# A change to a kernel

A Trainium2 kernel in raw Bass. Each change is traced through the code before it is run; then its result is given, and at the end why.

## The inputs

From the reference program:

~~~python
D_MODEL = 1024
BATCH = 1
SEQ = 512
DEPTH = 1
MEM_LEN = 256
FOX_HEADS = 8
FOX_HEAD_DIM = 64
DSA_HEADS = 8
DSA_HEAD_DIM = 64
IDX_HEADS = 8
IDX_DIM = 64
MEM_HEADS = 4
MEM_HEAD_DIM = 128
BRANCH_WIDTH = 512
N_BRANCHES = 3
D_FF = 2816
ROPE_THETA = 10000.0
Q_BLOCK = 128
TOPK_MAX = 256
EPS = 1e-6
SPLIT_SIZES = (
    BRANCH_WIDTH, BRANCH_WIDTH, BRANCH_WIDTH,
    FOX_HEADS,
    BRANCH_WIDTH, DSA_HEAD_DIM, DSA_HEAD_DIM,
    IDX_HEADS * IDX_DIM, IDX_DIM, IDX_HEADS,
    BRANCH_WIDTH,
    N_BRANCHES * D_MODEL,
)
SPLIT_POINTS = tuple(int(v) for v in np.cumsum(SPLIT_SIZES)[:-1])
D_IN = int(sum(SPLIT_SIZES))
HEAD_DIM = 64
N_HEADS_A = 8
N_KV_A = 2
N_HEADS_B = 8
N_KV_B = 2
WIDTH_A = N_HEADS_A * HEAD_DIM
WIDTH_B = N_HEADS_B * HEAD_DIM
MIX_WIDTH = WIDTH_A + WIDTH_B
WINDOW = 128
GRID_W = 64
D_FF_2 = ((8 * D_MODEL + 3 * 256 - 1) // (3 * 256)) * 256
IN_COLS = (N_HEADS_A + 2 * N_KV_A + N_HEADS_B + 2 * N_KV_B) * HEAD_DIM
def setup_inputs(seed=0):
    out = dict(first_inputs(seed))
    for name, value in second_inputs(seed + 1).items():
        if name != "x":
            out[name + "_2"] = value
    return out
def setup_inputs(seed=0):
    import zlib
    import numpy as np
    out = dict(_drawn_inputs(seed))
    spreads = {}
    factors = {'ffn1_norm': 3.6,
     'mix_norm': 3.261,
     'mem_norm': 8.0,
     'fox_q_norm': 8.0,
     'fox_k_norm': 8.0,
     'dsa_q_norm': 8.0,
     'dsa_k_norm': 8.0,
     'mem_q_norm': 8.0,
     'mem_k_norm': 8.0,
     'ffn2_norm': 5.041,
     'sink_b_2': 64.0,
     'norm_mix_pre_2': 7.77,
     'q_norm_a_2': 8.0,
     'k_norm_a_2': 8.0,
     'group_norm_a_2': 8.0,
     'group_norm_b_2': 8.0,
     'norm_mix_post_2': 8.0,
     'norm_ffn_pre_2': 8.0,
     'norm_ffn_post_2': 8.0}
    for name, (base, spread) in spreads.items():
        noise = np.random.default_rng([zlib.crc32(name.encode()), seed]).standard_normal(out[name].shape)
        drawn = base * np.exp(spread * noise) if base else spread * noise
        out[name] = __import__('jax').numpy.asarray(drawn.astype(out[name].dtype))
    for name, factor in factors.items():
        out[name] = (out[name] * factor).astype(out[name].dtype)
    return out
~~~

## The kernel

This version passes the check below. Parts that the changes do not touch are left out, as marked.

~~~python
from contextlib import ExitStack
import concourse.bass as bass
from concourse import mybir
ALU = mybir.AluOpType
ACT = mybir.ActivationFunctionType
AX = mybir.AxisListType
F32 = mybir.dt.float32
F32R = mybir.dt.float32r
I32 = mybir.dt.int32
P = 128
D = 1024
S = 512
MEM = 256
FF = 2816
HD = 64
KC = D // P
FT = FF // P
TT = S // P
# ... lines 19 to 26 left out
HEADS = 8
# ... lines 28 to 55 left out
SPL = 2
def two_blocks(nc, t, out):
    ctx = ExitStack()
    with ctx:
        def sem(name):
            return ctx.enter_context(nc.semaphore(name))
        top = [(nc.sbuf_base + 63) // 64 * 64]
        def at(name, shape, addr, dt=F32):
            return nc.alloc_sbuf_tensor_at(name, shape, dt, offset=addr)
# ... lines 65 to 88 left out
        sink = place("sink", [P, HEADS])
        sink_now = place("sink_now", [P, 8])
        best8 = place("best8", [P, TT, 8])
        work_at = top[0]
# ... lines 93 to 99 stand in the diff
        rot = const[:, C_ROT:C_ROT + P]
        base = top[0]
        u_at = base
        u_hi = at("u_hi", [P, KC, S], u_at, F32R)
        u_lo = at("u_lo", [P, KC, S], u_at + 16384, F32R)
# ... lines 105 to 114 left out
        oT = at("oT", [P, 12, S], o_at)
# ... lines 116 to 118 left out
        dq = at("dq", [P, 4, S], x_at + 8192)
# ... lines 120 to 146 left out
        dst, e_at = staging("d_", u_at, TT, 3 * HD)
# ... lines 148 to 152 left out
        o2T = at("o2T", [P, KC, S], a_at)
# ... lines 154 to 171 left out
        bank = [ctx.enter_context(nc.psum_tensor(f"bank{i}", [P, S], F32)) for i in range(8)]
        raw_loaded = [sem(f"raw_loaded{i}") for i in range(RAW)]
        c_stored = sem("c_stored")
        part_loaded = sem("part_loaded")
        hi_done = sem("hi_done")
        split_ready = sem("split_ready")
        unit_done = sem("unit_done")
        ld_const, ld_gain, ld_x, ld_pos, ld_mem, ld_tab, ld_sink, ld_c = (
            sem(n) for n in ("ld_const", "ld_gain", "ld_x", "ld_pos", "ld_mem", "ld_tab", "ld_sink",
                             "ld_c"))
        stored = [sem("stored0"), sem("stored1")]
        gain_zero, gain_t, gain_ready, const_r, xt_done, x_ready, trig, trig_a = (
            sem(n) for n in ("gain_zero", "gain_t", "gain_ready", "const_r", "xt_done", "x_ready", "trig",
                             "trig_a"))
        n_sq, n_acc, n_std, n_rec, n_t, n_hi, n_lo = (
            sem("n_" + n) for n in ("sq", "acc", "std", "rec", "t", "hi", "lo"))
        f_silu, f_prod, f_hi, f_lo, f_out = (sem("f_" + n) for n in ("silu", "prod", "hi", "lo", "out"))
        h_sq, h_raw, h_sum, h_std, h_rec, h_out = (
            sem("h_" + n) for n in ("sq", "raw", "sum", "std", "rec", "out"))
# ... lines 191 to 198 stand in the diff
            sem(n) for n in ("ix_s", "ix_relu", "ix_acc", "tk_max", "tk_rep", "tk_mask"))
        g_sig, o_split_hi, o_split, b_mul, b_add, b_hi, b_lo, res = (
            sem(n) for n in ("g_sig", "o_split_hi", "o_split", "b_mul", "b_add", "b_hi", "b_lo", "res"))
        mt_done, m_ready, ot_done, o_ready_a, o_ready_b = (
            sem(n) for n in ("mt_done", "m_ready", "ot_done", "o_ready_a", "o_ready_b"))
        block = ctx.enter_context(nc.Block())
        def cols(w, a, n=P):
            return w.rearrange("(c p) n -> p c n", p=P)[:, :, bass.ds(a, n)]
# ... lines 207 to 209 left out
        def _(sp):
# ... lines 211 to 224 left out
            def halves(u, slot, w, one, two, n):
                dst = raw_as(slot, KC)
# ... lines 227 to 230 left out
                first = value(16 * (part_count(u) + 1))
# ... lines 232 to 236 left out
            def ffn(u0, gate, up, down):
# ... lines 238 to 247 left out
                def rows(j, k):
# ... lines 249 to 304 left out
        def _(pool):
# ... lines 306 to 311 left out
            def split(u, i, k):
                first = isinstance(u, int) and u < SPL
# ... lines 314 to 320 left out
                pool.tensor_scalar(w_hi[:, s, :], raw[:, k, :], 1.0, 1.0, ALU.mult, ALU.mult).then_inc(hi_done, 1)
# ... lines 322 to 331 left out
        N_F1, N_MIX, N_MEM, N_F2, N_PRE, N_GRP, N_POST, N_FPRE, N_FPOST = range(9)
        SPLITS = {N_F1: 0, N_MIX: 1, N_MEM: 2, N_F2: 3, N_PRE: 4, N_GRP: 5, N_FPRE: 6}
        H_PREP, H_MEM, H_FOX, H_B2 = 0, 1, 9, 21
        R_PREP, R_MEM, R_FOX, R_B2 = 0, 2, 6, 10
        RR_PREP, RR_MEM, RR_B2 = 0, 2, 6
# ... lines 337 to 343 stand in the diff
            return 0, qt + 1
        def window(qt):
# ... lines 346 to 350 left out
        def q_blocks(keys, kb):
            q = [i for i in range(TT) if keys(i)[0] <= kb < keys(i)[1]]
            return q[0], q[-1] + 1
        def pair(st, keys, q=None, extra=None, extra_t=None, sinks=None):
            r = (slice(0, HD), slice(HD, P))
            return [{"st": st, "keys": keys, "q": q or (st["qh"], st["ql"]), "rows": r[e], "den": r[1 - e],
                     "v": slice(e * HD, e * HD + P), "e": e, "extra": extra, "extra_t": extra_t,
                     "sink": sinks + e if sinks is not None else None} for e in range(2)]
        def steps_of(heads):
            steps = []
            n = 0
            for h, job in enumerate(heads):
                nk = job["keys"](TT - 1)[1]
                for kb in range(nk):
                    steps.append((h, kb, kb, len(steps), n))
                    n += 1
# ... lines 367 to 372 stand in the diff
            return [(ident_r[:], masks_r[:, 0, :], qt * P, (qt + 1) * P),
                    (c_q[:, e, qt * P:(qt + 1) * P], c_k[:, e, lo * P:hi * P], 0, (hi - lo) * P)]
        def fox_extra_t(e, kb, q0, q1):
            return [(c_k[:, e, kb * P:(kb + 1) * P], c_q[:, e, q0 * P:q1 * P], 0, (q1 - q0) * P),
                    (masks_r[:, 0, :], ident_r[:], 0, P)]
        def dsa_extra(e, qt, lo, hi):
# ... lines 379 to 381 left out
        def dsa_extra_t(e, kb, q0, q1):
# ... lines 383 to 392 left out
        def band_t(e, kb, q0, q1):
            m = []
            if kb > q0:
                m.append((masks_r[:, 1, :], ident_r[:], 0, P))
            if kb < q1 - 1:
                m.append((masks_r[:, 2, :], ident_r[:], (kb + 1 - q0) * P, (kb + 2 - q0) * P))
            return m
# ... lines 400 to 406 stand in the diff
            b2_heads += pair(bst, window, q=q2[2 * k + 1], extra=lambda *a, k=k: band(q2[2 * k + 1][0], *a),
                             extra_t=band_t, sinks=2 * k)
        S_BANKS, T_BANKS, O_BANKS, DEN_BANK = (0, 1), (2, 3, 4), (6, 7), 5
        PV_LAG = 2
        @block.tensor
        def _(pe):
            def unit_mm(u, outs, rhs_hi, rhs_lo, n=S, per=None, before=None):
                slot = per[0] if per else 0
                pe.wait_ge(split_ready, u + 1)
                for c in range(KC):
# ... lines 417 to 422 left out
                    last = pe.matmul(outs[:, 0:n], wl, rhs_hi[:, c, :], start=False, stop=(c == KC - 1))
                last.then_inc(unit_done, 1)
# ... lines 425 to 437 left out
            def ffn(fi, u0, ni):
# ... lines 439 to 452 left out
                def down(j, slot, start, stop):
                    pe.wait_ge(split_ready, d0 + j + 1)
                    pe.wait_ge(f_lo, fi * FT + j + 1)
                    for m in (4, 5, 6, 7, 0, 1, 2, 3):
# ... lines 457 to 462 left out
                        last = pe.matmul(bank[m][:], wl, hid_hi[:, j, :], start=False, stop=stop)
                    last.then_inc(unit_done, 1)
# ... lines 465 to 476 left out
            def values(i_raw, b, src, n=TT):
                pe.wait_ge(v_raw, i_raw + 1)
                for kb in range(n):
# ... lines 480 to 486 stand in the diff
                    n = h * TT + qt
                    lo, hi = job["keys"](qt)
                    o = bank[S_BANKS[n % 2]]
                    if n >= 2:
                        pe.wait_ge(a_max, s0 + n - 1)
                    r, q, k = job["rows"], slice(qt * P, (qt + 1) * P), slice(lo * P, hi * P)
                    sums = [(job["q"][0][r, q], job["st"]["kh"][r, k], 0, (hi - lo) * P)]
                    if job["extra"]:
                        sums += job["extra"](job["e"], qt, lo, hi)
                    for i, (lhs, rhs, c0, c1) in enumerate(sums):
                        last = pe.matmul(o[:, c0:c1], lhs, rhs, start=i == 0, stop=i == len(sums) - 1)
                    last.then_inc(a_s, 1)
                def scores_t(h, i, kb, t):
                    job = heads[h]
# ... lines 501 to 503 left out
                    if t >= 3:
                        pe.wait_ge(a_e, t0 + t - 2)
# ... lines 506 to 517 left out
                def values_mm(h, i, kb, b):
                    job = heads[h]
# ... lines 520 to 524 left out
                    if kb == 0 and h >= 2:
                        pe.wait_ge(a_o, h0 + h - 1)
                    pe.wait_ge(a_pl, b0 + b + 1)
                    slot = b % nk
                    ph, pl = st["ph"][:, slot, c], st["pl"][:, slot, c]
# ... lines 530 to 535 left out
                    last = pe.matmul(o[:, c], vl, ph, start=False, stop=kb == nk - 1 and not ragged_last)
                    if ragged_last:
                        last = pe.matmul(o[:], zero_r[:], st["kh"][:], start=False, stop=True)
                    if job["den"] is None:
                        pe.matmul(bank[DEN_BANK][:], ones_r[:], ph, start=kb == 0, stop=False)
                        last = pe.matmul(bank[DEN_BANK][:], ones_r[:], pl, start=False, stop=kb == nk - 1)
                    last.then_inc(a_pv, 1)
                for qt in range(TT):
# ... lines 544 to 551 stand in the diff
                for h, i, kb, t, b in steps[-PV_LAG:]:
                    if kb is not None:
                        values_mm(h, i, kb, b)
# ... lines 555 to 559 left out
            for c in range(KC):
                for i in range(TT):
                    last = pe.transpose(bank[c][:, i * P:(i + 1) * P], x_tok[:, i, c * P:(c + 1) * P], ident)
                last.then_inc(xt_done, 1)
# ... lines 564 to 574 left out
            for i in range(TT):
                last = pe.transpose(bank[5][:, i * HD:(i + 1) * HD], W[7][0:HD, i * P:(i + 1) * P], ident[0:HD, 0:HD])
# ... lines 577 to 583 left out
            for c in range(KC):
                for i in range(MT):
                    last = pe.transpose(bank[c][:, i * P:(i + 1) * P], m_tok[:, i, c * P:(c + 1) * P], ident)
                last.then_inc(mt_done, 1)
# ... lines 588 to 590 left out
            def mem_head(i, first):
                u = U_MEM + 4 * i
                if not first:
                    pe.wait_ge(a_o, i)
                panel(u, 0, 2, U)
                unit_mm(u + 1, bank[3], m_hi, m_lo, n=MEM, per=(1,), before=norm_wait(N_MEM) if first else None)
# ... lines 597 to 601 left out
                pe.wait_ge(h_std, H_MEM + 2 * i + 1)
                pe.wait_ge(r_raw, RR_MEM + i + 1)
# ... lines 604 to 610 stand in the diff
            def fox_pair(i, first):
                u = U_FOX + 4 * i
                pe.wait_ge(a_o, A_FOX[3] + 2 * i)
# ... lines 614 to 621 left out
                pe.wait_ge(h_out, H_FOX + 3 * i + 3)
                rotate(6, W[5])
# ... lines 624 to 630 stand in the diff
            pe.wait_ge(a_o, A_DSA[3])
            pe.wait_ge(s_lo, S_IDX + 1)
            def index_pair(i, first):
                pe.wait_ge(s_lo, S_IDX + 2 + i)
                for k in range(6):
                    e, qt = k // 3, 1 + k % 3
                    n = (qt + 1) * P
                    r = slice(e * HD, (e + 1) * HD)
# ... lines 639 to 644 left out
                    pe.matmul(b, ist["ql"][r, q], ist["kh"][r, 0:n], start=False, stop=True).then_inc(ix_s, 1)
# ... lines 646 to 648 left out
            def gates(i, first):
                for k in range(4):
                    if not first:
# ... lines 652 to 654 left out
            with pe.Fori(1, 6) as i:
                gates(i, False)
            pe.wait_ge(ix_relu, 24)
            pe.wait_ge(g_sig, 24)
# ... lines 659 to 668 stand in the diff
                for kk in range(6):
                    k = 6 * it + kk
                    n = kk % 3
                    slot = kk % SPL
                    if not first or kk >= 3:
                        pe.wait_ge(b_mul, 2 * k - 4)
                    pe.wait_ge(split_ready, U_BR + k + 1)
                    for half in range(2):
                        o = bank[2 * n + half][:]
                        for c in range(4):
# ... lines 679 to 682 left out
                            last = pe.matmul(o, w_lo[:, slot, a:a + P], o_hi[:, oc, :], start=False, stop=(c == 3))
                    last.then_inc(unit_done, 1)
# ... lines 685 to 702 left out
            def key_head(i, first):
# ... lines 704 to 731 left out
                rotate(7, rtmp[:, 7, :])
                pe.wait_ge(r_raw, rr + 3)
# ... lines 734 to 740 stand in the diff
            pe.wait_ge(a_o, A_B2[3] + 16)
            norm_sum(N_GRP, groups=2)
            pe.wait_ge(n_std, N_GRP + 2)
            w_out(U_WO2, U, 8, norm_wait(N_GRP))
# ... lines 745 to 754 left out
            for i in range(TT):
# ... lines 756 to 758 left out
                for half in range(2):
                    for c in range(4):
                        last = pe.transpose(bank[2 * (i % 2) + half][:, c * P:(c + 1) * P],
# ... lines 762 to 764 left out
        def _(act):
            def copy(out_, in_, s, **kw):
                act.activation(out_, in_, ACT.Copy, **kw).then_inc(s, 1)
            def squares(ni, src, ready, n=S):
                for c in range(KC):
                    ready(c)
                    if ni * KC + c >= 2:
                        act.wait_ge(n_acc, ni * KC + c - 1)
                    act.activation(W[c % 2][:, 0:n], src[:, c, :], ACT.Square).then_inc(n_sq, 1)
# ... lines 774 to 781 left out
            def ffn(fi, u0):
# ... lines 783 to 787 left out
                def high(f, k):
                    act.wait_ge(f_prod, fi * FT + f + 1)
                    act.activation(hid_hi[:, f, :], W[8 + k], ACT.Copy).then_inc(f_hi, 1)
# ... lines 791 to 798 left out
            def head_square(i, u, b, sq, rw, n=S):
                act.wait_ge(unit_done, u + 1)
                act.activation(sq[:, 0:n], bank[b][:, 0:n], ACT.Square).then_inc(h_sq, 1)
                copy(rw[:, 0:n], bank[b][:, 0:n], h_raw)
            def head_std(i, b, sq, width, n=S):
                act.wait_ge(h_sum, i + 1)
                act.activation(sq[:, 0:n], bank[b][:, 0:n], ACT.Sqrt, scale=1.0 / width, bias=EPS).then_inc(h_std, 1)
            def raw_copy(u, b, dst):
                act.wait_ge(unit_done, u + 1)
                copy(dst, bank[b][:], r_raw)
# ... lines 809 to 824 stand in the diff
                    if b >= nk:
                        act.wait_ge(a_pv, b0 + b - nk + 1)
                    act.activation(job["st"]["ph"][:, b % nk, c], o[:, 0:(q1 - q0) * P], ACT.Exp)
# ... lines 828 to 833 stand in the diff
                    last = act.activation(st["vh"][:, :, 2 * e * HD:(2 * e + 1) * HD],
                                          bank[b][:].rearrange("p (k n) -> p k n", k=TT)[:, :, e * HD:(e + 1) * HD],
                                          ACT.Copy)
                last.then_inc(s_hi, 1)
# ... lines 838 to 879 left out
            act.activation(iw_tok[:], bank[5][:, 0:TT * HD].rearrange("p (i n) -> p i n", i=TT)[:, :, 32:32 + HEADS],
                           ACT.Copy, scale=float(HEADS ** -0.5 * HD ** -0.5)).then_inc(iw_ready, 1)
            act.wait_ge(fg, 3)
            act.activation(W[9][0:HEADS], W[9][0:HEADS], ACT.Exp).then_inc(fg_a, 1)
            act.wait_ge(fg_a, 1)
            act.activation(W[9][0:HEADS], W[9][0:HEADS], ACT.Ln, bias=1.0).then_inc(fg_a, 1)
            for c in range(KC):
                act.wait_ge(mt_done, c + 1)
                copy(mT[:, c, :], bank[c][:, 0:MEM], m_ready)
# ... lines 889 to 891 left out
            squares(N_MEM, mT, lambda c: act.wait_ge(m_ready, c + 1), MEM)
            norm_std(N_MEM, MEM)
            norm_hi(N_MEM, m_hi, MEM)
            act.wait_ge(n_lo, (N_MEM + 1) * KC)
            def mem_head(i, first):
                u, h = U_MEM + 4 * i, H_MEM + 2 * i
                head_square(h, u, 2, W[0], W[1])
                head_square(h + 1, u + 1, 3, W[2], W[3], MEM)
                head_std(h, 6, W[0], P)
                value_copy(u + 2, 4, W[4], MEM)
                head_std(h + 1, 7, W[2], P, MEM)
                raw_copy(u + 3, 5, W[5])
                act.wait_ge(h_out, h + 1)
                copy(mst["qh"][:], W[1], s_hi)
                act.wait_ge(h_out, h + 2)
# ... lines 907 to 913 stand in the diff
            def fox_pair(i, first):
                u, h = U_FOX + 4 * i, H_FOX + 3 * i
                if first:
                    act.wait_ge(c_one, 2)
                    act.wait_ge(c_stored, 32)
                for dst_, r in ((c_q, 0), (c_k, 2)):
                    act.dma_start(dst_[r:r + 2, :, :].bitcast(F32), c_dram[:, bass.ds(2 * i, 2), :]).then_inc(ld_c, 16)
                head_square(h, u, 2, W[0], W[1])
                head_square(h + 1, u + 1, 3, W[2], W[3])
                head_std(h, 6, W[0], HD)
                value_copy(u + 2, 4, W[6])
                head_std(h + 1, 7, W[2], HD)
                head_square(h + 2, u + 3, 5, W[4], W[5])
                act.wait_ge(h_out, h + 1)
                copy(fst["qh"][:], W[1], s_hi)
                act.wait_ge(h_out, h + 2)
# ... lines 930 to 936 stand in the diff
            act.wait_ge(a_o, A_DSA[3])
            copy(ist["kh"][:], ik[:], s_hi)
            def index_pair(i, first):
                if not first:
                    act.wait_ge(ix_s, 6 * i)
                copy(ist["qh"][:], iq[:, i, :], s_hi)
                for k in range(6):
                    n = (2 + k % 3) * P
                    act.wait_ge(ix_s, 6 * i + k + 1)
                    if not first or k >= 2:
                        act.wait_ge(ix_acc, 6 * i + k - 1)
                    act.activation(W[k % 2][:, 0:n], bank[k % 2][:, 0:n], ACT.Relu).then_inc(ix_relu, 1)
            index_pair(0, True)
            with act.Fori(1, 4) as i:
                index_pair(i, False)
            act.wait_ge(ix_s, 24)
            with act.Fori(0, 6) as i:
                for k in range(4):
                    act.wait_ge(unit_done, U_GATE + 4 * i + k + 1)
# ... lines 956 to 966 stand in the diff
            with act.Fori(0, 4) as i:
                for k in range(2):
                    m = 2 * i + k
                    act.wait_ge(b_add, 4 * i + 3 + k)
                    act.activation(mix_hi[:, m, :], W[3 * k], ACT.Copy).then_inc(b_hi, 1)
            squares(N_F2, hT, lambda c: act.wait_ge(res, c + 1))
# ... lines 973 to 976 left out
            squares(N_PRE, hT, f_here(1))
# ... lines 978 to 980 left out
            act.wait_ge(n_lo, (N_PRE + 1) * KC)
            def key_head(i, first):
                u = U_B2 + 8 * i
                h, r, s, vt = H_B2 + 3 * i, R_B2 + 6 * i, S_B2 + 8 * i, VT_B2 + 2 * i
                head_square(h, u, 2, W[0], W[1])
                value_copy(u + 1, 3, W[2])
                head_std(h, 6, W[0], HD)
                raw_copy(u + 2, 4, W[3])
                value_high(vt, 0, ast)
                value_copy(u + 3, 5, W[4])
# ... lines 991 to 997 left out
                for k in range(6):
                    act.wait_ge(r_out, r + k + 1)
# ... lines 1000 to 1011 stand in the diff
            squares(N_POST, mo, lambda c: act.wait_ge(res, KC + c + 1))
            norm_std(N_POST)
            squares(N_FPRE, hT, lambda c: act.wait_ge(x_ready, KC + c + 1))
# ... lines 1015 to 1017 left out
            squares(N_FPOST, fT, f_here(2))
# ... lines 1019 to 1025 left out
        def _(dve):
            def norm_recip(ni, std_no, n=S, groups=1, rec_no=None):
                for g in range(groups):
                    dve.wait_ge(n_std, std_no + g + 1)
                    dve.reciprocal(W[2 + g][:, 0:n], W[2 + g][:, 0:n]).then_inc(n_rec, 1)
            def norm_split(ni, std_no, src, g0, hi, lo, n=S, groups=1):
                norm_recip(ni, std_no, n, groups)
                per = KC // groups
                def low(c):
                    dve.wait_ge(n_hi, SPLITS[ni] * KC + c + 1)
                    dve.tensor_tensor(lo[:, c, :], W[4 + c % 2][:, 0:n], hi[:, c, :].bitcast(F32),
                                      ALU.subtract).then_inc(n_lo, 1)
# ... lines 1038 to 1066 left out
            def half_residual(m):
                dve.scalar_tensor_tensor(out=hT[:, m, :], in0=bank[m][:], scalar=0.5, in1=hT[:, m, :],
                                         op0=ALU.mult, op1=ALU.add).then_inc(f_out, 1)
            def head_norm(i, sq, rw, g, n=S):
                dve.wait_ge(h_std, i + 1)
                dve.reciprocal(sq[:, 0:n], sq[:, 0:n]).then_inc(h_rec, 1)
                dve.wait_ge(h_rec, i + 1)
                dve.scalar_tensor_tensor(out=rw[:, 0:n], in0=rw[:, 0:n], scalar=gain[:, g:g + 1], in1=sq[:, 0:n],
                                         op0=ALU.mult, op1=ALU.mult).then_inc(h_out, 1)
            def rope(j, src, b, cos, sin, tmp, dst_):
                dve.tensor_tensor(dst_, src, cos, ALU.mult).then_inc(r_cos, 1)
                if not isinstance(j, int) or j:
                    dve.wait_ge(r_out, j)
                dve.wait_ge(r_rot, j + 1)
                dve.tensor_tensor(tmp, bank[b][:], sin, ALU.mult).then_inc(r_sin, 1)
                dve.wait_ge(r_cos, j + 1)
                dve.wait_ge(r_sin, j + 1)
                dve.tensor_tensor(dst_, dst_, tmp, ALU.add).then_inc(r_out, 1)
            def low(i, dst_, src, hi):
# ... lines 1086 to 1092 stand in the diff
                    lo, hi = heads[h]["keys"](qt)
                    n = h * TT + qt
                    dve.wait_ge(a_s, s0 + n + 1)
                    dve.tensor_reduce(rowmax[:, h % 2, qt:qt + 1], bank[S_BANKS[n % 2]][:, 0:(hi - lo) * P], AX.X,
                                      ALU.max, negate=h not in sunk).then_inc(a_max, 1)
                def diagonal(h):
                    dve.wait_ge(a_max, s0 + TT * (h + 1))
                    neg = rowmax
                    if h in sunk:
                        neg = negmax
# ... lines 1103 to 1109 stand in the diff
                    last.then_inc(a_shift, 1)
                def low_part(h, i, kb, t, b):
                    job = heads[h]
                    nk = job["keys"](TT - 1)[1]
                    q0, q1 = q_blocks(job["keys"], kb)
                    c = slice(q0 * P, q1 * P)
# ... lines 1116 to 1151 stand in the diff
                    c = slice(2 * e * HD, (2 * e + 1) * HD)
                    last = dve.tensor_tensor(st["vl"][:, :, c],
                                             bank[b][:].rearrange("p (k n) -> p k n", k=TT)[:, :, e * HD:(e + 1) * HD],
                                             st["vh"][:, :, c].bitcast(F32), ALU.subtract)
                last.then_inc(s_lo, 1)
# ... lines 1157 to 1159 left out
            def norm_add(ni, std_no, src, g0, x0):
                norm_recip(ni, std_no)
                dve.wait_ge(n_rec, std_no + 1)
                def add(c):
                    dve.wait_ge(n_t, ni * KC + c + 1)
                    dve.tensor_tensor(hT[:, c, :], hT[:, c, :], W[4 + c % 2], ALU.add).then_inc(x_ready, 1)
                for c in range(KC):
                    if c >= 2:
                        dve.wait_ge(x_ready, x0 + c - 1)
                    dve.scalar_tensor_tensor(out=W[4 + c % 2], in0=src[:, c, :], scalar=gain[:, g0 + c:g0 + c + 1],
                                             in1=W[2], op0=ALU.mult, op1=ALU.mult).then_inc(n_t, 1)
# ... lines 1171 to 1182 left out
            for g, scale in ((G_FQ, HD ** -0.5), (G_DQ, HD ** -0.5), (G_QA, HD ** -0.5), (G_MQ, P ** -0.5)):
                last = dve.tensor_scalar(gain[:, g:g + 1], bank[7][:, g:g + 1], float(scale), None, ALU.mult)
# ... lines 1185 to 1234 left out
            dve.tensor_tensor_scan(e, W[6][0:HEADS], z, 0.0, ALU.mult, ALU.add).then_inc(fg, 1)
# ... lines 1236 to 1240 left out
            def mem_head(i):
                h, s = H_MEM + 2 * i, S_MEM + 3 * i
                head_norm(h, W[0], W[1], G_MQ)
                head_norm(h + 1, W[2], W[3], G_MK, MEM)
                low(s, mst["ql"][:], W[1], mst["qh"][:])
# ... lines 1246 to 1252 stand in the diff
            dve.memset(c_q[:].bitcast(F32), -1.0).then_inc(c_one, 1)
            dve.memset(c_k[:].bitcast(F32), 1.0).then_inc(c_one, 1)
            def fox_pair(i):
# ... lines 1256 to 1258 left out
                low(s, fst["ql"][:], W[1], fst["qh"][:])
                low(s + 1, fst["kl"][:], W[3], fst["kh"][:])
                value_low(s + 2, fst, 1)
# ... lines 1262 to 1268 stand in the diff
            def index_pair(i, first):
                low(S_IDX + 1 + i, ist["ql"][:], iq[:, i, :], ist["qh"][:])
                for k in range(6):
                    e, qt = k // 3, 1 + k % 3
                    n = (qt + 1) * P
                    sc, weight = score[:, qt, 0:n], iw_tok[:, qt, bass.ds(2 * i + e, 1)]
                    dve.wait_ge(ix_relu, 6 * i + k + 1)
                    if first and e == 0:
                        dve.tensor_scalar(sc, W[k % 2][:, 0:n], weight, None, ALU.mult).then_inc(ix_acc, 1)
                    else:
                        dve.wait_ge(ix_acc, 6 * i + k - 2)
                        dve.scalar_tensor_tensor(out=sc, in0=W[k % 2][:, 0:n], scalar=weight, in1=sc,
                                                 op0=ALU.mult, op1=ALU.add).then_inc(ix_acc, 1)
# ... lines 1282 to 1284 left out
            dve.wait_ge(ix_acc, 24)
            for qt in range(1, TT):
                d = score[:, qt, qt * P:(qt + 1) * P]
                dve.tensor_tensor(d, d, const[:, C_CAUSAL:C_CAUSAL + P], ALU.add).then_inc(tk_rep, 1)
            dve.wait_ge(tk_rep, TT - 1)
            found = dve.alloc_register("found")
            with dve.Fori(0, TOP_ROUNDS) as r:
                for qt in range(1, TT):
                    dve.max(best8[:, qt, :], score[:, qt, 0:(qt + 1) * P]).then_inc(tk_max, 1)
                for qt in range(1, TT):
                    sc = score[:, qt, 0:(qt + 1) * P]
                    dve.reg_mov(found, (TT - 1) * r + qt)
                    dve.wait_ge(ix_acc, 24)
# ... lines 1298 to 1300 left out
            for qt in range(1, TT):
                dve.tensor_scalar(topmask[:, qt, 0:(qt + 1) * P], score[:, qt, 0:(qt + 1) * P], TAKEN / 2, NEG,
                                  ALU.is_gt, ALU.mult).then_inc(tk_mask, 1)
# ... lines 1304 to 1312 stand in the diff
                dve.tensor_tensor(o_lo[:, c, :], oT[:, c, :], o_hi[:, c, :].bitcast(F32), ALU.subtract).then_inc(o_split, 1)
            def mixed(mp, first):
                if not first:
                    dve.wait_ge(b_lo, 2 * mp)
                for n in range(3):
                    dve.wait_ge(unit_done, U_BR + 3 * mp + n + 1)
                    for half in range(2):
                        dve.tensor_tensor(W[3 * half + n], bank[2 * n + half][:], sig[:, KC * n + 2 * mp + half, :],
                                          ALU.mult).then_inc(b_mul, 1)
                for half in range(2):
                    dve.wait_ge(b_mul, 6 * mp + 5 + half)
                    dve.tensor_tensor(W[3 * half], W[3 * half], W[3 * half + 1], ALU.add).then_inc(b_add, 1)
                for half in range(2):
                    dve.wait_ge(b_add, 4 * mp + 1 + half)
                    dve.tensor_tensor(W[3 * half], W[3 * half], W[3 * half + 2], ALU.add).then_inc(b_add, 1)
# ... lines 1328 to 1343 left out
            def key_head(i):
# ... lines 1345 to 1365 left out
                for k in range(6):
                    hi, lo = ((ast["kh"], ast["kl"]), (bst["kh"], bst["kl"]), *q2)[k]
                    dve.wait_ge(s_hi, s + 3 + k)
                    if k in (3, 5):
                        dve.scalar_tensor_tensor(out=lo[:], in0=rtmp[:, k, :], scalar=float(HD ** -0.5),
                                                 in1=hi[:].bitcast(F32), op0=ALU.mult, op1=ALU.subtract).then_inc(s_lo, 1)
# ... lines 1372 to 1379 stand in the diff
            for m in range(KC):
                dve.wait_ge(unit_done, U_WO2 + m + 1)
# ... lines 1382 to 1440 left out
~~~

## The check

Each version is built for the chip and then run in the instruction-level simulator with its race detector on. The run must end, and the outputs must be finite and agree with the reference within bounds. A version can fail by a data race, a semaphore race, a deadlock, NaN or inf, wrong values, a read of memory that it has not written, or a refusal by the build. The simulator fills memory that was never written with NaN and refuses most reads of bytes that still belong to an earlier tile.

## Change 1, to the kernel above

~~~diff
--- before.py
+++ after.py
@@ -93,7 +93,8 @@
         work = place("work", [P, 10, S])
         W = [work[:, i, :] for i in range(10)]
         shift = at("shift", [P, 2, S], work_at + 5 * 2048, F32R)
-        inverse, sink_e, prob = W[4], W[2:4], W[7:10]
+        q_second = (at("q_second_h", [P, S], work_at + 2048, F32R), at("q_second_l", [P, S], work_at + 3 * 2048, F32R))
+        den, sink_e, inverse, prob = W[0], W[2], W[4], W[7:10]
         ident = const[:, C_ID:C_ID + P]
         ones = const[:, C_ONE:C_ONE + P]
         blk64 = const[:, C_BLK:C_BLK + P]
@@ -191,8 +192,8 @@
         r_raw, r_rot, r_cos, r_sin, r_out = (sem("r_" + n) for n in ("raw", "rot", "cos", "sin", "out"))
         s_hi, s_lo = sem("s_hi"), sem("s_lo")
         v_raw, v_t = sem("v_raw"), sem("v_t")
-        a_s, a_max, a_neg, a_shift, a_t, a_e, a_pl, a_pv, a_den, a_rec, a_o, a_sink = (
-            sem("a_" + n) for n in ("s", "max", "neg", "shift", "t", "e", "pl", "pv", "den", "rec", "o", "sink"))
+        a_s, a_max, a_neg, a_shift, a_t, a_e, a_pl, a_pv, a_o, a_den, a_rec, a_out, a_sink = (
+            sem("a_" + n) for n in ("s", "max", "neg", "shift", "t", "e", "pl", "pv", "o", "den", "rec", "out", "sink"))
         iw_t, iw_ready, fg, fg_a, c_ready, c_one = (
             sem(n) for n in ("iw_t", "iw_ready", "fg", "fg_a", "c_ready", "c_one"))
         ix_s, ix_relu, ix_acc, tk_max, tk_rep, tk_mask = (
@@ -337,7 +338,7 @@
         S_MEM, S_FOX, S_IDX, S_DSA, S_B2 = 0, 12, 24, 29, 35
         VR_PREP, VR_MEM, VR_FOX, VR_B2 = 0, 1, 5, 9
         VT_MEM, VT_FOX, VT_DSA, VT_B2 = 0, 4, 8, 9
-        A_MEM, A_FOX, A_DSA, A_B2 = (0, 0, 0, 0), (16, 8, 8, 4), (48, 40, 40, 12), (80, 72, 72, 20)
+        A_MEM, A_FOX, A_DSA, A_B2 = (0, 0, 0, 0, 0), (16, 8, 8, 4, 4), (48, 40, 40, 12, 8), (80, 72, 72, 20, 12)
         def done_before(base, per, i):
             return tuple(a + b * i for a, b in zip(base, per))
         def causal(qt):
@@ -367,6 +368,8 @@
                 if job["sink"] is not None:
                     steps.append((h, nk, None, len(steps), n))
             return steps
+        def last_step(steps, h):
+            return max(x[3] for x in steps if x[0] == h and x[2] is not None)
         def last_block(steps, h):
             return max(x[4] for x in steps if x[0] == h and x[2] is not None) + 1
         def fox_extra(e, qt, lo, hi):
@@ -400,7 +403,8 @@
         mem_heads = [{"st": mst, "keys": memory, "q": (mst["qh"], mst["ql"]), "rows": slice(0, P), "den": None,
                       "v": slice(0, P), "e": 0, "extra": None, "extra_t": None, "sink": None}]
         fox_heads = pair(fst, causal, extra=fox_extra, extra_t=fox_extra_t)
-        dsa_heads = pair(dst, causal, extra=dsa_extra, extra_t=dsa_extra_t)
+        dsa_heads = (pair(dst, causal, extra=dsa_extra, extra_t=dsa_extra_t)
+                     + pair(dst, causal, q=q_second, extra=dsa_extra, extra_t=dsa_extra_t))
         b2_heads = []
         for k in range(2):
             b2_heads += pair(ast, whole, q=q2[2 * k])
@@ -480,7 +484,7 @@
                     last = pe.transpose(bank[b][:, kb * P:(kb + 1) * P], src[:, kb * P:(kb + 1) * P], ident)
                 last.then_inc(v_t, 1)
             def attend(done, heads):
-                s0, t0, b0, h0 = done
+                s0, t0, b0, h0 = done[:4]
                 steps = steps_of(heads)
                 def scores(h, qt):
                     job = heads[h]
@@ -544,8 +548,9 @@
                     scores(0, qt)
                 for x, (h, i, kb, t, b) in enumerate(steps):
                     scores_t(h, i, kb, t)
-                    if h + 1 < len(heads) and i < TT:
-                        scores(h + 1, i)
+                    if h + 1 < len(heads) and i < TT // 2:
+                        scores(h + 1, 2 * i)
+                        scores(h + 1, 2 * i + 1)
                     if x >= PV_LAG and steps[x - PV_LAG][2] is not None:
                         h_, i_, kb_, t_, b_ = steps[x - PV_LAG]
                         values_mm(h_, i_, kb_, b_)
@@ -604,7 +609,7 @@
                 rotate(6, W[5])
                 pe.wait_ge(s_lo, S_MEM + 3 * i + 3)
                 pe.wait_ge(r_out, R_MEM + i + 1)
-                attend(done_before(A_MEM, (4, 2, 2, 1), i), mem_heads)
+                attend(done_before(A_MEM, (4, 2, 2, 1, 1), i), mem_heads)
             mem_head(0, True)
             with pe.Fori(1, 4) as i:
                 mem_head(i, False)
@@ -624,7 +629,7 @@
                 pe.wait_ge(s_lo, S_FOX + 3 * i + 3)
                 pe.wait_ge(ld_c, 32 * (i + 1))
                 pe.wait_ge(r_out, R_FOX + i + 1)
-                attend(done_before(A_FOX, (8, 8, 8, 2), i), fox_heads)
+                attend(done_before(A_FOX, (8, 8, 8, 2, 1), i), fox_heads)
             fox_pair(0, True)
             with pe.Fori(1, 4) as i:
                 fox_pair(i, False)
@@ -659,10 +664,10 @@
             values(VR_PREP, 1, dvT)
             pe.wait_ge(s_lo, S_DSA + 2)
             pe.wait_ge(tk_mask, 3)
-            with pe.Fori(0, 4) as i:
-                pe.wait_ge(a_o, A_DSA[3] + 2 * i)
-                pe.wait_ge(s_lo, S_DSA + 3 + i)
-                attend(done_before(A_DSA, (8, 8, 8, 2), i), dsa_heads)
+            with pe.Fori(0, 2) as i:
+                pe.wait_ge(a_o, A_DSA[3] + 4 * i)
+                pe.wait_ge(s_lo, S_DSA + 4 + 2 * i)
+                attend(done_before(A_DSA, (16, 16, 16, 4, 2), i), dsa_heads)
             pe.wait_ge(o_split, 3)
             pe.wait_ge(a_o, A_B2[3])
             def branches(it, first):
@@ -734,7 +739,7 @@
                 pe.wait_ge(r_out, r + 4)
                 rotate(6, rtmp[:, 8, :])
                 pe.wait_ge(s_lo, s + 8)
-                attend(done_before(A_B2, (32, 36, 32, 8), i), b2_heads)
+                attend(done_before(A_B2, (32, 36, 32, 8, 4), i), b2_heads)
             key_head(0, True)
             with pe.Fori(1, 2) as i:
                 key_head(i, False)
@@ -809,16 +814,17 @@
             def value_copy(u, b, dst, n=S):
                 act.wait_ge(unit_done, u + 1)
                 copy(dst[:, 0:n], bank[b][:, 0:n], v_raw)
-            def attend(done, heads):
-                s0, t0, b0, h0 = done
-                for h, i, kb, t, b in steps_of(heads):
+            def attend(done, heads, put):
+                s0, t0, b0, h0, g0 = done
+                steps = steps_of(heads)
+                def exps(h, i, kb, t, b):
                     job = heads[h]
                     o = bank[T_BANKS[t % 3]]
                     act.wait_ge(a_t, t0 + t + 1)
                     if kb is None:
-                        act.activation(sink_e[h % 2], o[:], ACT.Exp,
-                                       bias=sink_now[:, job["sink"]:job["sink"] + 1]).then_inc(a_e, 1)
-                        continue
+                        r, k = job["rows"], job["sink"]
+                        act.activation(sink_e[r], o[r, :], ACT.Exp, bias=sink_now[r, k:k + 1]).then_inc(a_e, 1)
+                        return
                     nk = job["keys"](TT - 1)[1]
                     q0, q1 = q_blocks(job["keys"], kb)
                     c = slice(q0 * P, q1 * P)
@@ -828,6 +834,21 @@
                     if b >= 3:
                         act.wait_ge(a_pl, b0 + b - 2)
                     act.activation(prob[b % 3][:, c], o[:, 0:(q1 - q0) * P], ACT.Exp).then_inc(a_e, 1)
+                def output(h):
+                    job = heads[h]
+                    r, o = job["rows"], bank[O_BANKS[h % 2]]
+                    act.wait_ge(a_pv, b0 + last_block(steps, h))
+                    if h >= 2 and h % 2 == 0:
+                        act.wait_ge(a_rec, g0 + h // 2)
+                    act.activation(put(r, h // 2), o[r, :], ACT.Copy)
+                    act.activation(den[r], bank[DEN_BANK][:] if job["den"] is None else o[job["den"], :],
+                                   ACT.Copy).then_inc(a_o, 1)
+                ends = {last_step(steps, h): h for h in range(len(heads))}
+                for x in range(len(steps) + PV_LAG + 1):
+                    if x < len(steps):
+                        exps(*steps[x])
+                    if x - PV_LAG - 1 in ends:
+                        output(ends[x - PV_LAG - 1])
             def value_high(vt, b, st):
                 act.wait_ge(v_t, vt + 1)
                 for e in range(2):
@@ -907,7 +928,7 @@
                 copy(mst["kh"][:], W[3][:, 0:MEM], s_hi)
                 act.wait_ge(v_t, VT_MEM + i + 1)
                 copy(mst["vh"][:], bank[1][:, 0:MEM].rearrange("p (k n) -> p k n", k=MT), s_hi)
-                attend(done_before(A_MEM, (4, 2, 2, 1), i), mem_heads)
+                attend(done_before(A_MEM, (4, 2, 2, 1, 1), i), mem_heads, lambda r, g: oT[r, 8 + i, :])
             mem_head(0, True)
             with act.Fori(1, 4) as i:
                 mem_head(i, False)
@@ -930,7 +951,7 @@
                 copy(fst["kh"][:], W[3], s_hi)
                 value_high(VT_FOX + i, 1, fst)
                 head_std(h + 2, 0, W[4], HD)
-                attend(done_before(A_FOX, (8, 8, 8, 2), i), fox_heads)
+                attend(done_before(A_FOX, (8, 8, 8, 2, 1), i), fox_heads, lambda r, g: oT[r, i, :])
             fox_pair(0, True)
             with act.Fori(1, 4) as i:
                 fox_pair(i, False)
@@ -956,11 +977,13 @@
                     act.activation(sig[:, 4 * i + k, :], bank[2 + k][:], ACT.Sigmoid).then_inc(g_sig, 1)
             copy(dst["kh"][:], dk[:], s_hi)
             value_high(VT_DSA, 1, dst)
-            with act.Fori(0, 4) as i:
-                act.wait_ge(a_t, A_DSA[1] + 8 * i)
-                copy(dst["qh"][:], dq[:, i, :], s_hi)
-                attend(done_before(A_DSA, (8, 8, 8, 2), i), dsa_heads)
-            act.wait_ge(a_o, A_B2[3])
+            with act.Fori(0, 2) as i:
+                act.wait_ge(a_t, A_DSA[1] + 16 * i)
+                copy(dst["qh"][:], dq[:, bass.ds(2 * i, 1), :], s_hi)
+                copy(q_second[0][:], dq[:, bass.ds(2 * i + 1, 1), :], s_hi)
+                attend(done_before(A_DSA, (16, 16, 16, 4, 2), i), dsa_heads,
+                       lambda r, g: oT[r, bass.ds(2 * i + 4 + g, 1), :])
+            act.wait_ge(a_out, A_B2[4])
             for n in range(3):
                 copy(o_hi[:, 4 * n:4 * n + 4, :], oT[:, 4 * n:4 * n + 4, :], o_split_hi)
             act.wait_ge(o_split, 3)
@@ -1000,12 +1023,13 @@
                     dst_ = (ast["kh"], bst["kh"], q2[0][0], q2[1][0], q2[2][0], q2[3][0])[k]
                     copy(dst_[:], rtmp[:, k, :], s_hi, scale=(1.0 if k < 2 else HD ** -0.5) if k in (3, 5) else 1.0)
                 copy(sink_now[:, 0:4], sink[:, bass.ds(4 * i, 4)], a_sink)
-                attend(done_before(A_B2, (32, 36, 32, 8), i), b2_heads)
+                attend(done_before(A_B2, (32, 36, 32, 8, 4), i), b2_heads,
+                       lambda r, g: o2T[r, (g % 2) * 4 + 2 * i + g // 2, :])
             act.wait_ge(ld_sink, 16)
             key_head(0, True)
             with act.Fori(1, 2) as i:
                 key_head(i, False)
-            squares(N_GRP, o2T, lambda c: act.wait_ge(a_o, A_B2[3] + 16))
+            squares(N_GRP, o2T, lambda c: act.wait_ge(a_out, A_B2[4] + 8))
             norm_std(N_GRP, groups=2)
             norm_hi(N_GRP, u_hi)
             act.wait_ge(unit_done, U_WO2 + 8)
@@ -1086,7 +1110,7 @@
                 dve.wait_ge(s_hi, i + 1)
                 dve.tensor_tensor(dst_, src, hi.bitcast(F32), ALU.subtract).then_inc(s_lo, 1)
             def attend(done, heads, put, sink0=0):
-                s0, t0, b0, h0 = done
+                s0, t0, b0, h0, g0 = done
                 steps = steps_of(heads)
                 sunk = [h for h, job in enumerate(heads) if job["sink"] is not None]
                 def maxes(h, qt):
@@ -1103,7 +1127,7 @@
                         k = heads[h]["sink"]
                         dve.tensor_scalar(negmax[:, h % 2, :], rowmax[:, h % 2, :], sink_now[:, k:k + 1], -1.0, ALU.max,
                                           ALU.mult).then_inc(a_neg, 1)
-                        dve.wait_ge(a_neg, sink0 + sunk.index(h) + 1)
+                        dve.wait_ge(a_neg, 2 * sink0 + sunk.index(h) + 1)
                     for qt in range(TT):
                         last = dve.tensor_scalar(shift[:, h % 2, qt * P:(qt + 1) * P], ident, neg[:, h % 2, qt:qt + 1],
                                                  None, ALU.mult)
@@ -1116,36 +1140,34 @@
                     dve.wait_ge(a_e, t0 + t + 1)
                     dve.tensor_tensor(job["st"]["pl"][:, b % nk, c], prob[b % 3][:, c],
                                       job["st"]["ph"][:, b % nk, c].bitcast(F32), ALU.subtract).then_inc(a_pl, 1)
-                def output(h):
-                    job = heads[h]
-                    r = job["rows"]
-                    o = bank[O_BANKS[h % 2]]
-                    dve.wait_ge(a_pv, b0 + last_block(steps, h))
-                    den = bank[DEN_BANK][:] if job["den"] is None else o[job["den"], :]
-                    if h in sunk:
-                        t = max(x[3] for x in steps if x[0] == h)
-                        dve.wait_ge(a_e, t0 + t + 1)
-                        dve.tensor_tensor(sink_e[h % 2][r], den, sink_e[h % 2][r], ALU.add).then_inc(a_den, 1)
-                        dve.wait_ge(a_den, sink0 + sunk.index(h) + 1)
-                        den = sink_e[h % 2][r]
-                    dve.reciprocal(inverse[r], den).then_inc(a_rec, 1)
-                    dve.wait_ge(a_rec, h0 + h + 1)
-                    dve.tensor_tensor(put(h), o[r, :], inverse[r], ALU.mult).then_inc(a_o, 1)
+                def output(g):
+                    last = min(2 * g + 1, len(heads) - 1)
+                    dve.wait_ge(a_o, h0 + last + 1)
+                    if last in sunk:
+                        k = sink0 + sunk.index(last) // 2 + 1
+                        dve.wait_ge(a_e, t0 + max(x[3] for x in steps if x[0] == last) + 1)
+                        dve.tensor_tensor(den, den, sink_e, ALU.add).then_inc(a_den, 1)
+                        dve.wait_ge(a_den, k)
+                    dve.reciprocal(inverse, den).then_inc(a_rec, 1)
+                    dve.wait_ge(a_rec, g0 + g + 1)
+                    o = put(slice(0, P), g)
+                    dve.tensor_tensor(o, o, inverse, ALU.mult).then_inc(a_out, 1)
                 for qt in range(TT):
                     maxes(0, qt)
                 diagonal(0)
-                ends = {max(x[3] for x in steps if x[0] == h): h for h in range(len(heads))}
-                for x in range(len(steps) + PV_LAG + 2):
-                    if x < len(steps):
-                        h, i = steps[x][:2]
-                        if h + 1 < len(heads) and i < TT:
-                            maxes(h + 1, i)
+                groups = (len(heads) + 1) // 2
+                ends = {last_step(steps, min(2 * g + 1, len(heads) - 1)): g for g in range(groups)}
+                for x in range(len(steps) + PV_LAG + 3):
+                    h, i = steps[x][:2] if x < len(steps) else (len(heads), 0)
+                    if h + 1 < len(heads) and i < TT // 2:
+                        maxes(h + 1, 2 * i)
+                        maxes(h + 1, 2 * i + 1)
+                    if h + 1 < len(heads) and i == TT // 2:
+                        diagonal(h + 1)
                     if 1 <= x <= len(steps) and steps[x - 1][2] is not None:
                         low_part(*steps[x - 1])
-                    if x < len(steps) and i == TT - 1 and h + 1 < len(heads):
-                        diagonal(h + 1)
-                    if x - PV_LAG - 1 in ends:
-                        output(ends[x - PV_LAG - 1])
+                    if x - PV_LAG - 2 in ends:
+                        output(ends[x - PV_LAG - 2])
             def value_low(i, st, b):
                 dve.wait_ge(s_hi, i + 1)
                 for e in range(2):
@@ -1246,7 +1268,7 @@
                 low(s + 1, mst["kl"][:], W[3][:, 0:MEM], mst["kh"][:])
                 low(s + 2, mst["vl"][:], bank[1][:, 0:MEM].rearrange("p (k n) -> p k n", k=MT), mst["vh"][:])
                 rope(R_MEM + i, W[5], 6, cos1[:], sin1[:], W[6], iq[:, i, :])
-                attend(done_before(A_MEM, (4, 2, 2, 1), i), mem_heads, lambda h: oT[:, 8 + i, :])
+                attend(done_before(A_MEM, (4, 2, 2, 1, 1), i), mem_heads, lambda r, g: oT[r, 8 + i, :])
             with dve.Fori(0, 4) as i:
                 mem_head(i)
             value_ones(fst)
@@ -1262,7 +1284,7 @@
                 head_norm(h + 2, W[4], W[5], G_DQ)
                 dve.wait_ge(h_out, h + 3)
                 rope(R_FOX + i, W[5], 6, cos1[:], sin1[:], W[7], dq[:, i, :])
-                attend(done_before(A_FOX, (8, 8, 8, 2), i), fox_heads, lambda h: oT[fox_heads[h]["rows"], i, :])
+                attend(done_before(A_FOX, (8, 8, 8, 2, 1), i), fox_heads, lambda r, g: oT[r, i, :])
             with dve.Fori(0, 4) as i:
                 fox_pair(i)
             low(S_IDX, ist["kl"][:], ik[:], ist["kh"][:])
@@ -1304,9 +1326,11 @@
             low(S_DSA, dst["kl"][:], dk[:], dst["kh"][:])
             value_ones(dst)
             value_low(S_DSA + 1, dst, 1)
-            with dve.Fori(0, 4) as i:
-                low(S_DSA + 2 + i, dst["ql"][:], dq[:, i, :], dst["qh"][:])
-                attend(done_before(A_DSA, (8, 8, 8, 2), i), dsa_heads, lambda h: oT[dsa_heads[h]["rows"], 4 + i, :])
+            with dve.Fori(0, 2) as i:
+                low(S_DSA + 2 + 2 * i, dst["ql"][:], dq[:, bass.ds(2 * i, 1), :], dst["qh"][:])
+                low(S_DSA + 3 + 2 * i, q_second[1][:], dq[:, bass.ds(2 * i + 1, 1), :], q_second[0][:])
+                attend(done_before(A_DSA, (16, 16, 16, 4, 2), i), dsa_heads,
+                       lambda r, g: oT[r, bass.ds(2 * i + 4 + g, 1), :])
             for n in range(3):
                 c = slice(4 * n, 4 * n + 4)
                 dve.wait_ge(o_split_hi, n + 1)
@@ -1372,8 +1396,8 @@
                     else:
                         dve.tensor_tensor(lo[:], rtmp[:, k, :], hi[:].bitcast(F32), ALU.subtract).then_inc(s_lo, 1)
                 dve.wait_ge(a_sink, i + 1)
-                attend(done_before(A_B2, (32, 36, 32, 8), i), b2_heads, sink0=4 * i,
-                       put=lambda h: o2T[b2_heads[h]["rows"], (h // 2 % 2) * 4 + 2 * i + h // 4, :])
+                attend(done_before(A_B2, (32, 36, 32, 8, 4), i), b2_heads, sink0=2 * i,
+                       put=lambda r, g: o2T[r, (g % 2) * 4 + 2 * i + g // 2, :])
             with dve.Fori(0, 2) as i:
                 key_head(i)
             norm_split(N_GRP, N_GRP, o2T, G_GN, u_hi, u_lo, groups=2)
~~~

### Trace

1. The hunks, in order.
 - Layout: `q_second` aliases W[1] and W[3] (`work_at + 2048` and `+ 3 * 2048`); `den` is W[0], `sink_e` is W[2], `inverse` stays W[4], `prob` stays W[7:10].
 - Semaphores: `a_out` is new. `A_*` tuples get a fifth field, the group count.
 - `last_step` is new. `dsa_heads` grows to four heads, two of them on `q_second`.
 - PE: `attend` slices `done[:4]`, scores are issued two per step, and DSA loops twice.
 - ACT: `attend` takes `put`; `exps` writes one `sink_e`; new `output` copies the O bank to oT/o2T and the denominator to `den`, then raises `a_o`. DSA copies two q panels. The waits before the o split and before N_GRP use `a_out`.
 - DVE: `output(g)` waits `a_o`, works on the pair, raises `a_rec` and `a_out`. `diagonal` moves earlier, and the `sink0` factors change.

2. Counts first. Memory: four calls, one head, one group each, so `a_out` reaches 4 and `A_FOX[4]` is 4. Fox adds 4, giving 8 = `A_DSA[4]`. DSA adds 2 × 2, giving 12 = `A_B2[4]`. B2 has 8 heads, so 4 groups per call, 8 over two calls, matching `A_B2[4] + 8`. `a_o` keeps 4, 12, 20, 36. DSA's s0 moves by 16 per trip: 48, 64, 80. t0 gives 40, 56, 72. All agree with the constants.

3. Paired score issue: can PE and DVE block each other? During head 0, step i=0, PE issues n=4 and n=5, needing `a_max` at 3 and 4, which the four `maxes(0, qt)` supply. At i=1, n=6 and 7 need 5 and 6, supplied by DVE's `maxes(1, 0)` and `maxes(1, 1)` at x=0. PE's first `scores_t` of head 1 needs the diagonal, which DVE writes at x=2. No cycle.

4. Earlier diagonal: can it overwrite a `shift` slot still in use? `diagonal(h+1)` at i=2 reuses head h-1's slot. At i=1 DVE ran `low_part(h, 0)`, which waited `a_e` for head h's block 0. That exp followed PE's `scores_t(h, 0)`, and the Trainium skill says matmuls complete in program order, so head h-1's reads are finished. Closed.

5. Sink counts. `a_den` rises once per sunk group; call i has two, and `sink0=2*i` gives waits 1, 2, then 3, 4. `a_neg` rises per sunk head, four per call, and `2 * sink0` gives 0 and 4. Both are right. The single `sink_e` is reused between group 1 and group 3; `output(4)` on ACT waits `a_rec` at g0+2, after group 1's add. The sink exps of heads 6 and 7 come later on ACT. Closed.

6. `den` within one attend. Even head h≥2 waits `a_rec >= g0 + h//2`, so the previous group's reciprocal has read W[0] before ACT rewrites its first half; the odd head's write follows it on ACT. Inside a call this holds.

7. `den` across calls: what protects W[0] when the next head starts? Take memory, i=0 to i=1. At the end of attend, ACT runs `output(0)`: it writes oT and W[0], then raises `a_o` to 1. The `h >= 2` guard never applies with one head. ACT then enters `mem_head(1)` and runs `head_square(h, u, 2, W[0], W[1])`. Its only guard is `act.wait_ge(unit_done, u + 1)`, followed by an ACT.Square write into W[0].

8. Does `unit_done` imply that DVE has read W[0]? PE in `mem_head(1)` runs `pe.wait_ge(a_o, i)` with i=1, then `panel(u, 0, 2, U)`. Formerly `a_o` was raised by DVE's last multiply, so this wait meant DVE had finished. Now ACT raises it, before DVE even starts: DVE runs `dve.wait_ge(a_o, h0 + last + 1)` = 1, then `dve.reciprocal(inverse, den)`, reading W[0] into W[4]. Both PE's new panel and DVE's reciprocal hang off the same `a_o` event. Nothing printed orders them against each other. Neither `a_rec` nor `a_out` is waited on by PE or by ACT on this path.

9. Can another chain close it? ACT's earlier wait in the call, `a_pv`, comes from PE. `a_pl` waits cover only DVE's low parts, before the reciprocal. `panel`'s body and SP's and Pool's waits are partly left out; the printed lines make unit arrival depend on `split_ready`, and no printed line there names `a_rec` or `a_out`. So ACT's write of W[0] and DVE's read of it are unordered: a write-after-read race. W[4] is exposed too: `value_copy(u + 2, 4, W[4], MEM)` writes `inverse` after `unit_done`, while DVE's `tensor_tensor(o, o, inverse)` may still be reading it.

10. Fox has the same shape: PE waits `a_o >= 16 + 2*i - 12`, that is `A_FOX[3] + 2*i` = 4 + 2i, now an ACT event. ACT's next `head_square` writes W[0], and DVE's pair reciprocal reads it. The B2 `head_square(h, u, 2, W[0], W[1])` repeats this on its second trip.

11. Correction to step 10: the first expression there is a slip; A_FOX[3] is simply 4. The ordering argument is unchanged.

12. DSA's q_second: ACT writes W[1] after `act.wait_ge(a_t, 40)`, already met by fox. The last index relu used W[1] (i=3, k=5), and DVE reads it for `ix_acc` 24. ACT's last `ix_acc` wait is 6·3+5-1 = 22. Its later waits are `ix_s`, `unit_done` and `v_t`; PE's printed waits before `values(VR_PREP, 1, dvT)` are `ix_relu` and `g_sig`. DVE's final read of W[1] is thus unordered with this write as well. Second trip: `a_t >= 56` covers PE's reads of the first pair of panels, so that trip is sound. `s_lo` waits 33 and 35 match S_DSA+4+2i, and S_B2 = 35.

13. Operands: `dq[:, bass.ds(2 * i, 1), :]` carries a unit middle dim against a [P, S] output. The element count is 512 on both sides; the Trainium skill does not say how the builder treats this, so no weight is put on it. ACT reading PSUM and writing SBUF is legal, and O banks remain protected because ACT, the new reader, raises `a_o`.

14. Weighing: values and counts come out right on a favourable schedule, and no deadlock appears. The earliest fault is the memory loop's second head: ACT's square into W[0] against DVE's reciprocal of `den`, with no order on any schedule. W[4] and the W[1] alias add more of the same kind. The forecast is a data race, with a modest reserve for the shape of the `ds` operands.

Verdict before the run: it fails with a data race (chance of passing: 6 in 100).

### Result

The version failed with a data race.

~~~text
RaceCondition: Single-core race (core 0)
WRITE(work_67) without proper synchronization with prior op READ(work_67) which is DVE instruction #175, but this WRITE is only synchronized with DVE instructions through #174.
Prior Instruction I-8356 : DVE Reciprocal wait:S[a_o]>=R[DVE_tmp_8353] out=[dt.float32@work_67_set+2048:[[5120, 128], [1, 512]]] in=[dt.float32@work_67_set:[[5120, 128], [1, 512]]]  update:S[a_rec]++1
Current Instruction I-6596 : ACT Activation wait:S[unit_done]>=R[Activation_tmp_6593] out=[dt.float32@work_67_set:[[5120, 128], [1, 512]]] in=[dt.float32@bank2_set:[[512, 128], [1, 512]], 0, 1, 0] func=ActivationFunctionType.Square  update:S[h_sq]++1
~~~

## Trying a fix

Steps 7 to 9 found it: DVE #175, `Reciprocal`, reads `den` (`work_67`) while ACT's `Square` writes it; ACT is synchronized through #174 only. Waiting for `a_out` at ACT's `attend` end covers every loop, hidden lines included. Step 12's W[1] alias needs `ix_acc` 24.

~~~diff
--- before.py
+++ after.py
@@ -850,4 +850,5 @@
                     if x - PV_LAG - 1 in ends:
                         output(ends[x - PV_LAG - 1])
+                act.wait_ge(a_out, g0 + (len(heads) + 1) // 2)
             def value_high(vt, b, st):
                 act.wait_ge(v_t, vt + 1)
@@ -976,4 +977,5 @@
                     act.wait_ge(unit_done, U_GATE + 4 * i + k + 1)
                     act.activation(sig[:, 4 * i + k, :], bank[2 + k][:], ACT.Sigmoid).then_inc(g_sig, 1)
+            act.wait_ge(ix_acc, 24)
             copy(dst["kh"][:], dk[:], s_hi)
             value_high(VT_DSA, 1, dst)
~~~

`a_out` rises with a call's last multiply, after the reads of `den`, `sink_e` and `inverse`, so ACT cannot reuse W[0], W[2] or W[4] early. The last `a_o` precedes the wait, so no cycle arises; group totals 4, 8, 12 and 20 match. `ix_acc` ends at 24. The remaining risk is the unit dimension of the `bass.ds` operands and orderings in left-out lines that relied on `a_o` coming from DVE; a pass is likelier than not. Chance of passing: 77 in 100.

The patched version passed the check.

The run confirms that the waits together are accepted; the patched version was not run on a chip. The `a_out` wait orders only what follows it on ACT and what waits for ACT's later increments. It does not by itself cover a left-out wait of another engine on `a_o`; that none needed more rests on the passing run. The `ix_acc` hunk was not tested alone. The `a_out` wait cures the fault, but adds more order than needed: between the DSA trips it also holds the q copies, which write only `dst["qh"]` and W[1], until the pair's multiply. It gives up that overlap; paired outputs and `q_second` remain. No further place to mend shows in the printed lines.

## Why change 1 failed

The rule that decides the case comes from the message and the code: a write to scratch must be ordered after the earlier read, and two events that both follow one increment are not ordered against each other by it alone. Before the change DVE's last multiply raised `a_o`, so PE's wait before the next head also covered the reciprocal.

A chip has the same hazard: the Trainium skill's architecture overview says the engines run independently and unsynced access to the same memory is a real hazard. The intervening matmuls only make a bad overlap less probable; no chip run shows it.

The trace in hindsight. Steps 7 and 8 decided it, and the message confirms their pair, though it does not name the loop; the memory loop's second head is likely. Step 9 rested partly on left-out lines; the message settles that nothing there ordered this write.

Step 10's claim about B2 rests on left-out lines, the start of PE's `key_head`; no run reported that place. The index relu's write of W[0] was already ordered: it waits for `ix_s`, and PE's matmuls that raise `ix_s` wait for `s_lo` at `S_IDX + 1`, which DVE raises after fox's last output.

Step 12's W[1] fault was not reported by any run; it stands on the printed waits, and the patched version orders it. Step 13's doubt about the `ds` operands is settled: the patched version passed with them.

To carry over. When a change moves the increment of a semaphore to another engine's earlier instruction, list every wait on it and check which reads and writes the old increment covered, including scratch reused by the next loop trip.
